# A change to a kernel

A Trainium2 kernel in raw Bass. Each change is traced through the code before it is run; then its result is given, and at the end why.

## The inputs

From the reference program:

~~~python
D_MODEL = 1024
BATCH = 1
SEQ = 256
DEPTH = 2
DEC_BATCH = 8
DEC_SEQ = 8
PAST_LEN = 2048
PAGE_SIZE = 128
BRANCH_WIDTH = D_MODEL // 2
N_BRANCH = 3
LRU_WIDTH = BRANCH_WIDTH
LRU_BLOCKS = 8
LRU_BLOCK = LRU_WIDTH // LRU_BLOCKS
CONV_WIDTH = 4
LRU_C = 8.0
MLA_HEADS = 8
QK_NOPE = 64
QK_ROPE = 32
QK_HEAD = QK_NOPE + QK_ROPE
V_HEAD = BRANCH_WIDTH // MLA_HEADS
Q_LORA = D_MODEL // 4
KV_LORA = D_MODEL // 4
ROPE_THETA = 10000.0
Q_BLOCK = 128
ATTN_SCALE = QK_HEAD ** -0.5
CHUNK = 128
SGU_WIDTH = BRANCH_WIDTH
SGU_GROUPS = 4
SGU_GROUP_DIM = SGU_WIDTH // SGU_GROUPS
D_FF = ((8 * D_MODEL + 3 * 256 - 1) // (3 * 256)) * 256
EPS = 1e-6
NEG_INF = -1e30
OFF_CQ = LRU_WIDTH
OFF_CKV = OFF_CQ + Q_LORA
OFF_KPE = OFF_CKV + KV_LORA
OFF_U = OFF_KPE + QK_ROPE
OFF_V = OFF_U + SGU_WIDTH
OFF_G = OFF_V + SGU_WIDTH
IN_WIDTH = OFF_G + N_BRANCH * D_MODEL
kernel_name = 'hybrid_rglru_mla_chunkmlp_decode_step'
~~~

The reference program's inputs, by name, type and shape:

~~~text
x_prompt: float32 [1, 256, 1024]
x_sample: float32 [8, 8, 1024]
cache_kv_latent: float32 [2, 160, 128, 256]
cache_k_rope: float32 [2, 160, 128, 32]
page_table: int32 [8, 16]
state_rglru_h: float32 [2, 8, 512]
state_rglru_conv: float32 [2, 8, 3, 512]
attn_norm: float32 [2, 1024]
w_in: float32 [2, 1024, 5152]
conv_w: float32 [2, 4, 512]
conv_b: float32 [2, 512]
lru_gate_a_w: float32 [2, 8, 64, 64]
lru_gate_a_b: float32 [2, 8, 64]
lru_gate_x_w: float32 [2, 8, 64, 64]
lru_gate_x_b: float32 [2, 8, 64]
lru_lambda: float32 [2, 512]
q_a_norm: float32 [2, 256]
w_uq: float32 [2, 256, 768]
kv_a_norm: float32 [2, 256]
w_ukv: float32 [2, 256, 1024]
q_nope_norm: float32 [2, 64]
q_rope_norm: float32 [2, 32]
k_nope_norm: float32 [2, 64]
k_rope_norm: float32 [2, 32]
sgu_ln_g: float32 [2, 512]
sgu_ln_b: float32 [2, 512]
sgu_w: float32 [2, 4, 128, 128]
sgu_b: float32 [2, 4, 128]
w_branch: float32 [2, 3, 512, 1024]
w_out: float32 [2, 1024, 1024]
ffn_norm: float32 [2, 1024]
w_gate: float32 [2, 1024, 2816]
w_up: float32 [2, 1024, 2816]
w_down: float32 [2, 2816, 1024]
~~~

## The kernel

This version passes the check below. Parts that the changes do not touch are left out, as marked.

~~~python
from contextlib import ExitStack
import numpy as np
import concourse.bass as bass
from concourse import mybir
DEPTH, D, SEQ, NB, NT = 2, 1024, 256, 8, 8
TS = NB * NT
T = SEQ + TS
KT = D // 128
H, DN, DR, DV = 8, 64, 32, 64
HT = H * NT
KVL = 256
PAGE, NPG, PAST, NPHYS = 128, 16, 2048, 160
NF = 2816 // 128
UNIT = 1024
SLOTS = 3
N_A, N_D, N_E, N_F, N_G = 19, 36, 8, 2 * NF, NF
UNITS = N_A + N_D + N_E + N_F + N_G
U_D, U_E, U_F, U_G = N_A, N_A + N_D, N_A + N_D + N_E, N_A + N_D + N_E + N_F
# ... lines 19 to 31 left out
MERGE = (0, 2, 1)
PAIR_BANK = (4, 6, 7, 5)
def _columns(parts):
    at, n = {}, 0
    for name, width in parts:
        at[name] = (n, n + width)
# ... lines 38 to 45 left out
def build_program(nc, ins, outs):
# ... lines 47 to 71 left out
    y2_hi, y2_lo = sb("y2_hi", [128, 4, T], f32r), sb("y2_lo", [128, 4, T], f32r)
# ... lines 73 to 106 left out
    ge = sb("ge", [128, 4, T], on=st3)
# ... lines 108 to 185 left out
        def at(self, l, n):
            return l * self.per_layer + (n + self.credit)
# ... lines 188 to 247 left out
    y2h = Signal("y2_hi_ready", 1)
    y2_ready = Signal("y2_ready", 1)
# ... lines 250 to 470 left out
    def _(pool):
# ... lines 472 to 496 left out
        for l in range(DEPTH):
# ... lines 498 to 553 left out
            for r in range(2):
                rows = slice(32 * r, 32 * r + 32)
# ... lines 556 to 616 left out
            def split_probabilities(q, k):
# ... lines 618 to 623 left out
                at, src = slice(4 * (k % 2), 4 * (k % 2) + 4), prob[:, 4 * k:4 * k + 4, :]
# ... lines 625 to 632 left out
            def rows_lo(q, m):
                pool.wait_ge(rows_hi.sem, rows_hi.at(l, q * (NPG // 2) + (m + 1)))
                pool.sem_inc(waits_passed, 1)
                at, src = slice(2 * (m % 2), 2 * (m % 2) + 2), slice(2 * (m % 4), 2 * (m % 4) + 2)
                nc.gpsimd.tensor_tensor(r_lo[:, at, :], rrow[:, src, :], f(r_hi[:, at, 0:KVL]), ALU.subtract).then_inc(rows_split.sem, 1)
            def sequence(b, par, values=True, last=False):
                for c in range(NCH):
# ... lines 640 to 645 left out
                    if c == 0 and isinstance(b, int) and b == 0:
                        pool.wait_ge(y2_ready.sem, y2_ready.at(l, 1))
# ... lines 648 to 685 left out
    def _(pe):
# ... lines 687 to 691 left out
        def tiles(out, slot, pairs, first=True, last=True):
            for n, (t, a_hi, a_lo) in enumerate(pairs):
                c = slice(128 * t, 128 * t + 128)
                for m, (w, a) in enumerate(((w_hi, a_hi), (w_hi, a_lo), (w_lo, a_hi))):
                    done = mm(out, w[:, slot, c], a, start=first and n == 0 and m == 0,
                              stop=last and n == len(pairs) - 1 and m == 2)
            return done
# ... lines 699 to 702 left out
        def unit_by_tiles(l, u, slot, bank, half):
            pe.wait_ge(lo_done.sem, lo_done.at(l, u + 1))
            pe.wait_ge(bank_free[bank].sem, banks.take(l, bank))
            for k in range(KT):
                pe.wait_ge(h_ready.sem, h_ready.at(l, half * KT + k + 1))
                done = tiles(PS[:, bank, 0:T], slot, [(k, h_hi[:, k, :], h_lo[:, k, :])], first=k == 0, last=k == KT - 1)
            done.then_inc(unit_done.sem, 1)
# ... lines 710 to 717 left out
        def project(l):
# ... lines 719 to 775 left out
            for j, b in enumerate((0, 1, 2, 7)):
                pe.wait_ge(bank_free[b].sem, banks.take(l, b))
                c = slice(32 + 128 * (j % 2), 160 + 128 * (j % 2))
# ... lines 779 to 790 left out
            grouped(PS[:, 6, 0:T], ones[:], [ge[:, j, :] for j in range(4)]).then_inc(var_mm.sem, 1)
# ... lines 792 to 847 left out
        def prompt_attention(l):
            def scores(h):
# ... lines 850 to 852 left out
                for qt, c0, n in ((0, 0, 128), (1, 128, 256)):
                    t = slice(128 * qt, 128 * qt + 128)
# ... lines 855 to 950 left out
        def sequence(l, b, par, tail=True, values=True, older=True):
            for p in range(NPG):
# ... lines 953 to 965 left out
                if tail and p == 11:
                    seq_max(l, b - 1, 4)
                if tail and p == 13:
# ... lines 969 to 977 left out
        def pages(l):
            for b in range(4):
                pe.wait_ge(bank_free[b].sem, banks.last(l, b))
            sequence(l, 0, 0, tail=False, values=False, older=False)
# ... lines 982 to 990 left out
        def pages_end_and_first_round(l):
# ... lines 992 to 1027 left out
            pe.wait_ge(y2_ready.sem, y2_ready.at(l, 1))
# ... lines 1029 to 1039 left out
        y_tiles = [(y0_hi, y0_lo), (y1_hi, y1_lo), (y2_hi, y2_lo)]
# ... lines 1041 to 1057 left out
        def ffn(l):
            def merged_product(m, ks):
                for k in ks:
                    if m == 0:
                        pe.wait_ge(mg.sem, mg.at(l, k + 1))
                    done = tiles(PS[:, m % 4, 0:T], (U_E + m) % SLOTS, [(k, mg_hi[:, k, :], mg_lo[:, k, :])],
                                 first=k == 0, last=k == KT - 1)
                return done
# ... lines 1066 to 1126 left out
    def _(act):
# ... lines 1128 to 1185 left out
        def project(l):
# ... lines 1187 to 1251 left out
            A(ge[:], va[:], ACT.Square).then_inc(gsq.sem, 1)
# ... lines 1253 to 1260 left out
            A(ge[:], ge[:], ACT.Tanh, scale=GELU_C).then_inc(gth.sem, 1)
# ... lines 1262 to 1274 left out
            A(ge[:], mu[:], ACT.Ln, bias=ones[:, 0:1])
# ... lines 1276 to 1282 left out
            A(ge[:], va[:], ACT.Square).then_inc(varsq.sem, 1)
# ... lines 1284 to 1287 left out
        def spatial_and_attention_inputs(l):
# ... lines 1289 to 1296 left out
            for r in (2, 3):
                rows = slice(32 * r, 32 * r + 32)
# ... lines 1299 to 1331 left out
        def prompt_attention(l):
# ... lines 1333 to 1346 left out
            A(ge[:], ua[:], ACT.Square).then_inc(gsq.sem, 1)
            for h in range(H):
                if h + 1 < H:
                    exps(h + 1)
                if h == 1:
                    act.wait_ge(garg.sem, garg.at(l, 2))
                    A(ge[:], ge[:], ACT.Tanh, scale=GELU_C).then_inc(gth.sem, 1)
                if h == 4:
                    act.wait_ge(sgu_y.sem, sgu_y.at(l, 2))
                    A(y2_hi[:], ge[:], ACT.Copy).then_inc(y2h.sem, 1)
# ... lines 1357 to 1376 left out
        def page_rows_hi(l, q, m):
# ... lines 1378 to 1380 left out
            at, src = slice(2 * (m % 2), 2 * (m % 2) + 2), slice(2 * (m % 4), 2 * (m % 4) + 2)
# ... lines 1382 to 1398 left out
        def sequence(l, b, par, tail=True, last=False):
# ... lines 1400 to 1402 left out
            for p in range(NPG):
# ... lines 1404 to 1414 left out
                if not tail and p in (4, 8):
                    split(l, U_D + p // 4 - 1)
                if not tail and p == 10:
# ... lines 1418 to 1422 left out
                if tail and p == 0:
                    seq_log(l, b - 1, 1 - par)
                if tail and p == 2:
                    seq_rs(l, b - 1, 1 - par)
                if tail and p == 14:
# ... lines 1428 to 1432 left out
        def pages(l):
            sequence(l, 0, 0, tail=False)
# ... lines 1435 to 1530 left out
    def _(dve):
# ... lines 1532 to 1538 left out
        def lo(out, whole, hi_):
            return V.tensor_tensor(out, whole, f(hi_), ALU.subtract)
        def over(t, n, at=1):
# ... lines 1542 to 1571 left out
        def project(l):
# ... lines 1573 to 1610 left out
            lo(cq_lo[:], cq[:], cq_hi[:]).then_inc(clo.sem, 1)
# ... lines 1612 to 1627 left out
            lo(lat_lo[:], lat[:], lat_hi[:]).then_inc(clo.sem, 1)
# ... lines 1629 to 1631 left out
            V.scalar_tensor_tensor(ge[:], ge[:], GELU_A, va[:], ALU.add, ALU.mult).then_inc(garg.sem, 1)
# ... lines 1633 to 1643 left out
            V.scalar_tensor_tensor(va[:], ge[:], 1.0, va[:], ALU.add, ALU.mult).then_inc(gelu.sem, 1)
# ... lines 1645 to 1653 left out
            for r in range(2):
                rows = slice(64 * r, 64 * r + 64)
# ... lines 1656 to 1660 left out
            V.tensor_tensor(mu[:], mu[:], ge[:], ALU.subtract).then_inc(lru_diff.sem, 1)
# ... lines 1662 to 1696 left out
        def spatial_and_attention_inputs(l):
# ... lines 1698 to 1702 left out
            lo(y0_lo[:], ti[:], y0_hi[:]).then_inc(y0_ready.sem, 1)
        def new_latent_lo(l):
            dve.wait_ge(latnew_ready.sem, latnew_ready.at(l, 1))
            low = latnew[TS:2 * TS, 0:KVL]
            lo(low, PS[TS:2 * TS, 2, 0:KVL], low).then_inc(latnew_ready.sem, 1)
# ... lines 1708 to 1715 left out
        def spatial_gelu(l, g):
            dve.wait_ge(gth.sem, gth.at(l, 2))
            V.scalar_tensor_tensor(ua[:, g, :], ge[:, g, :], 1.0, ua[:, g, :], ALU.add, ALU.mult)
        def spatial_gated(l, g):
            dve.drain()
            V.scalar_tensor_tensor(ge[:, g, :], ua[:, g, :], 0.5, va[:, g, :], ALU.mult, ALU.mult).then_inc(sgu_y.sem, 1)
        def prompt_attention(l):
# ... lines 1723 to 1747 left out
            V.scalar_tensor_tensor(ge[:], ge[:], GELU_A, ua[:], ALU.add, ALU.mult).then_inc(garg.sem, 1)
# ... lines 1749 to 1752 left out
            first, second = slice(0, 2), slice(2, 4)
# ... lines 1754 to 1762 left out
            pages_lo(l, 0, 0)
            normalised(5)
            normalised(6)
            masked_max(7)
            pair_lo(l, 0)
            normalised(7)
            pair_lo(l, 1)
            pages_lo(l, 0, 1)
            pair_lo(l, 2)
            pair_lo(l, 3)
        def pair_lo(l, j):
            dve.wait_ge(y1h.sem, y1h.at(l, j + 1))
            lo(y1_lo[:, j, 0:SEQ], PS[:, PAIR_BANK[j], 0:SEQ], y1_hi[:, j, 0:SEQ])
            release(PAIR_BANK[j])
        def pages_lo(l, b, c):
            dve.wait_ge(pt_hi.sem, pt_hi.at(l, b * NCH + (c + 1)))
            lo(lt_lo[:, c % 2].rearrange("p j (i c) -> p j i c", i=CHUNK), tpage[:, c % TBUF, :, 0:4].rearrange("p i j c -> p j i c"),
               lt_hi[:, c % 2, 0:4].rearrange("p j (i c) -> p j i c", i=CHUNK)).then_inc(pt_lo.sem, 1)
        def normed_scores(l, b, par, second):
            dve.wait_ge(s_rs.sem, s_rs.at(l, b + 1))
            half = NPG // 2
            at = slice(half, NPG) if second else slice(0, half)
            inv = kss[:, par, at].rearrange("p a (h o) -> p a h o", o=1).to_broadcast([128, half, H, NT])
            by_head = sraw[:, par, at].rearrange("p a (h t) -> p a h t", h=H)
            V.tensor_tensor(by_head, by_head, inv, ALU.mult)
        def with_rotary_scores(l, b, par, second):
            half = NPG // 2
            at = slice(half, NPG) if second else slice(0, half)
            dve.drain()
            V.tensor_tensor(sraw[:, par, at], sraw[:, par, at], srot[:, par, at], ALU.add)
        def rotary_scores(l, b, c, par):
            V.tensor_reduce(srot[:, par, 2 * c:2 * c + 2].rearrange("p v c -> p (v c)"),
                            PS[:, 6 - c % 2, 0:4 * HT].rearrange("p (s x) -> p x s", s=2), AX.X, ALU.add).then_inc(rot_added.sem, 1)
        def of_seq(t, b):
            return t[:, b, :] if isinstance(b, int) else t[:, bass.ds(b, 1), :].rearrange("p o c -> p (o c)")
        def halves_max(l, b, par):
            dve.drain()
            V.tensor_tensor(srot[:, par, 0:NPG // 2], sraw[:, par, 0:NPG // 2], sraw[:, par, NPG // 2:NPG], ALU.max)
        def page_max(l, b, par):
            dve.drain()
            V.tensor_reduce(m1[:], srot[:, par, 0:NPG // 2].rearrange("p a c -> p c a"), AX.X, ALU.max)
            dve.drain()
            V.tensor_tensor(m1[0:TS, :], m1[0:TS, :], of_seq(snew, b)[0:TS], ALU.max).then_inc(s_m1.sem, 1)
        def row_max(l, b, bank):
            dve.wait_ge(s_m1T.sem, s_m1T.at(l, b + 1))
            V.tensor_reduce(mx[0:HT, 0:1], PS[0:HT, bank, 0:128], AX.X, ALU.max)
            dve.drain()
            V.tensor_scalar_mul(mx[0:HT, 1:1 + HT], cst("ident")[0:HT, 0:HT], mx[0:HT, 0:1]).then_inc(s_diag.sem, 1)
        def shift(l, b, par, bank):
            dve.wait_ge(s_mb.sem, s_mb.at(l, b + 1))
            mb = PS[:, bank, 128:128 + HT]
            V.tensor_tensor(nope(par), nope(par), over(mb, NPG), ALU.subtract)
            if not (isinstance(b, int) and b == 0):
                dve.wait_ge(pv_mm.sem, pv_mm.at(l, b * NPG + (1 - NPG)))
            V.tensor_tensor(snp[:], of_seq(snew, b), mb, ALU.subtract).then_inc(s_sub.sem, 1)
        def copy_values(l, b):
            dve.wait_ge(pv_mm.sem, pv_mm.at(l, b * NPG + NPG))
            V.tensor_copy(olat[:], PS[:, 7, 0:ROW]).then_inc(s_ev.sem, 1)
        def normalise(l, b, bank):
            dve.wait_ge(s_l.sem, s_l.at(l, b + 1))
            V.reciprocal(linv[:], PS[:, bank, 320:322])
            dve.drain()
            V.tensor_scalar_mul(olat[:, 0:KVL], olat[:, 0:KVL], linv[:, 0:1]).then_inc(s_o.sem, 1)
        def keep(l, b, bank):
            dve.wait_ge(s_oT.sem, s_oT.at(l, b + 1))
            for k in range(2):
                last = V.tensor_copy(olatT[:, k, :, bass.ds(b * NT, NT)],
                                     PS[:, bank, 192 + 64 * k:256 + 64 * k].rearrange("p (h t) -> p h t", h=H))
            last.then_inc(s_done.sem, 1)
        def sequence(l, b, par, tail=True, older=True, last=False):
            for p in range(NPG):
                s = p % 2
                if p % CHUNK == 0:
                    if isinstance(b, int) and b == 0 and p == 0:
                        pass
                    elif p + CHUNK < NPG:
                        pages_lo(l, b, p // CHUNK + 1)
                    elif not last:
                        pages_lo(l, b + 1, 0)
                dve.wait_ge(pk_sq.sem, pk_sq.at(l, b * NPG + (p + 1)))
# ... lines 1843 to 1854 stand in the diff
                    normed_scores(l, b - 1, 1 - par, p == 5)
                if tail and p in (4, 6):
                    with_rotary_scores(l, b - 1, 1 - par, p == 6)
                if older and p == 7:
                    normalise(l, b - 3, 4)
                if tail and p == 7:
                    halves_max(l, b - 1, 1 - par)
                if tail and p == 9:
                    page_max(l, b - 1, 1 - par)
                if tail and p == 11:
                    row_max(l, b - 1, 4)
                if tail and p == 13:
                    shift(l, b - 1, 1 - par, 4)
        def pages(l):
            sequence(l, 0, 0, tail=False, older=False)
            sequence(l, 1, 1, older=False)
            sequence(l, 2, 0, older=False)
            with dve.Fori(0, (NB - 4) // 2) as i:
                sequence(l, 2 * i + 3, 1)
                sequence(l, 2 * i + 4, 0)
            sequence(l, NB - 1, 1, last=True)
        def branch(l, r, o):
            n, a = MERGE[o // 4], o % 4
            j = 3 * a + n
            if o % 2:
                dve.wait_ge(unit_done.sem, unit_done.at(l, U_D + ROUND * r + 12 + o // 2 + 1))
            else:
                dve.wait_ge(proj_mm.sem, proj_mm.at(l, 6 * r + o // 2 + 1))
            dve.wait_ge(gate_th.sem, gate_th.at(l, 12 * r + j + 1))
            if n == 0:
                V.scalar_tensor_tensor(acc[:, a, :], th[:, j, :], 1.0, PS[:, a, 0:T], ALU.add, ALU.mult)
                release(a)
            else:
                V.scalar_tensor_tensor(th[:, j, :], th[:, j, :], 1.0, PS[:, a, 0:T], ALU.add, ALU.mult)
                release(a)
                last = V.tensor_tensor(acc[:, a, :], acc[:, a, :], th[:, j, :], ALU.add)
                if n == MERGE[2]:
                    last.then_inc(mg_sum.sem, 1)
        def gate(l, r, j):
            dve.wait_ge(unit_done.sem, unit_done.at(l, U_D + ROUND * r + j + 1))
            V.tensor_tensor(th[:, j, :], PS[:, j % 4, 0:T], rb[:], ALU.mult).then_inc(z_scaled.sem, 1)
            release(j % 4)
        def merged_lo(l, k):
            dve.wait_ge(mgh.sem, mgh.at(l, k + 1))
            lo(mg_lo[:, k, :], acc[:, k % 4, :], mg_hi[:, k, :]).then_inc(mg.sem, 1)
        def pages_end_and_first_round(l):
            b = NB - 1
            copy_values(l, b - 2)
            split(l, U_D + 2)
            gate(l, 0, 0)
            normalise(l, b - 2, 4)
            for second in (False, True):
                normed_scores(l, b, 1, second)
                with_rotary_scores(l, b, 1, second)
            split(l, U_D + 3)
            gate(l, 0, 1)
            keep(l, b - 2, 4)
            halves_max(l, b, 1)
            page_max(l, b, 1)
            split(l, U_D + 4)
            gate(l, 0, 2)
            row_max(l, b, 5)
            split(l, U_D + 5)
            gate(l, 0, 3)
            shift(l, b, 1, 5)
            split(l, U_D + 6)
            gate(l, 0, 4)
            copy_values(l, b - 1)
            split(l, U_D + 7)
            gate(l, 0, 5)
            split(l, U_D + 8)
            normalise(l, b - 1, 4)
            gate(l, 0, 6)
            split(l, U_D + 9)
            keep(l, b - 1, 4)
            gate(l, 0, 7)
            split(l, U_D + 10)
            gate(l, 0, 8)
            split(l, U_D + 11)
            gate(l, 0, 9)
# ... lines 1935 to 1946 left out
            lo(y1_lo[:, :, SEQ:T], PS[:, 6, 0:4 * TS].rearrange("p (j t) -> p j t", j=4), y1_hi[:, :, SEQ:T]).then_inc(y1_ready.sem, 1)
# ... lines 1948 to 1968 left out
        def ffn(l):
# ... lines 1970 to 1980 left out
            def hidden(fi, c, i, step, gb, ub, s):
# ... lines 1982 to 1996 left out
                if isinstance(fi, int):
                    lo(hid_lo[:, fi, :], fhd[:, s, :], hid_hi[:, fi, :]).then_inc(hid.sem, 1)
                else:
                    lo(hid_lo[:, bass.ds(fi, 1), :].rearrange("p o t -> p (o t)"), fhd[:, s, :],
# ... lines 2001 to 2047 left out
def _layer_stream(p, l):
# ... lines 2049 to 2057 left out
    for r in range(2):
        for m in range(4 * r, 4 * r + 4):
            units.append(gates[:, m])
        part = br[4 * r:4 * r + 4][:, :, list(MERGE)].transpose(2, 0, 1, 3, 4).reshape(6, 2, 128, 4, 128)
        units.append(part.transpose(0, 2, 1, 3, 4).reshape(6, 128, 8, 128))
# ... lines 2063 to 2103 left out
def _spatial_small(w):
    o = np.zeros((128, 4, TS), w.dtype)
    for b in range(NB):
        r = slice(NT * b, NT * b + NT)
# ... lines 2108 to 2158 left out
~~~

## The check

Each version is built for the chip and then run in the instruction-level simulator with its race detector on. The run must end, and the outputs must be finite and agree with the reference within bounds. A version can fail by a data race, a semaphore race, a deadlock, NaN or inf, wrong values, a read of memory that it has not written, or a refusal by the build. The simulator fills memory that was never written with NaN and refuses most reads of bytes that still belong to an earlier tile. The race detector takes semaphore waits and drains, with what follows from them, as order. Queue order serves between TensorE's matmuls and transposes, except in the row-tile case below; on another engine it does not order a compute instruction's write after an earlier compute instruction's read, whatever the distance. It also counts as data races, when nothing orders them, two engines on one PSUM bank and 32-partition quadrant, reads included; two matmuls from different row tiles of one tiling mode into one bank and quadrant; and two Pool instructions in which different Q7 cores both read or both write the same 16 partitions, the cores being counted from each operand's start partition. A wait on an engine's compute instruction covers its earlier compute instructions. Most reads of SBUF or PSUM bytes last written under another tensor's name are refused, padding included.

## Change 1, to the kernel above

~~~diff
--- before.py
+++ after.py
@@ -1843,12 +1843,15 @@
                 V.tensor_reduce(kss[:, par, p, :], ksqp[:, s, :].rearrange("p (h c) -> p h c", h=H), AX.X, ALU.add).then_inc(pk_ss.sem, 1)
                 if p % CHUNK == 1:
                     rotary_scores(l, b, p // CHUNK, par)
-                if not tail and p in (4, 8):
+                if not tail and p in (1, 3):
+                    part = slice(p - 1, p + 1)
+                    dve.wait_ge(y2h.sem, y2h.at(l, 1))
+                    done = lo(y2_lo[:, part], ge[:, part], y2_hi[:, part])
+                    if p == 3:
+                        done.then_inc(y2_ready.sem, 1)
+                if not tail and p in (5, 9):
                     split(l, U_D + p // 4 - 1)
-                if not tail and p == 2:
-                    dve.wait_ge(y2h.sem, y2h.at(l, 1))
-                    lo(y2_lo[:], ge[:], y2_hi[:]).then_inc(y2_ready.sem, 1)
-                if not tail and p == 6:
+                if not tail and p == 7:
                     dve.wait_ge(sn_ready.sem, sn_ready.at(l, 1))
                     V.tensor_copy(snew[TS:2 * TS], snew[0:TS]).then_inc(sn_ready.sem, 1)
                 if tail and p in (3, 5):
~~~

### Trace

1. Hunk by hunk, all in DVE `sequence`.
 - The y2 low part moves from `p == 2` (one op) to p = 1 and p = 3. It touches `ge`, `y2_hi`, `y2_lo`, a wait on `y2h`, and an increment of `y2_ready` at p = 3 only.
 - `split` moves from p in (4, 8) to (5, 9).
 - The `snew` copy with its `sn_ready` wait and increment moves from p = 6 to 7.
 - No PSUM bank, tag or allocation is new.

2. Do the slices cover the tensor? At p=1, `slice(p - 1, p + 1)` is 0:2; at p=3 it is 2:4. `y2_lo` and `y2_hi` are `[128, 4, T]` and `ge` is `[128, 4, T]`, so all four groups are written once. `lo` passes `f(hi_)` a sliced AP elsewhere too, as in `lo(mg_lo[:, k, :], ...)`. Both inputs are SBUF and all operands are full 128 partitions, so they start in one quadrant. The operands are legal for VectorE.

3. Do the split indices hold? 5 // 4 - 1 = 0 and 9 // 4 - 1 = 1, giving `U_D` and `U_D + 1`, as 4 and 8 gave. The next DVE split printed is `split(l, U_D + 2)` in `pages_end_and_first_round`. Order and number of increments are unchanged.

4. How often do the branches run? Only `sequence(l, 0, 0, tail=False, older=False)` has `tail=False`, so once per layer. `y2_ready` still rises once per layer, as `Signal("y2_ready", 1)` requires. The first half has no increment. Does the increment on the second half cover it? A wait on an engine's compute instruction covers its earlier compute instructions, and p=1 precedes p=3 on VectorE. PE's `pe.wait_ge(y2_ready.sem, y2_ready.at(l, 1))` therefore sees both halves.

5. Are the reads and writes ordered at the earlier point, p=1? `ge` is finished by DVE `spatial_gated`, which increments `sgu_y`. ACT waits for `sgu_y.at(l, 2)`, writes `y2_hi` and increments `y2h`. DVE waits for `y2h.at(l, 1)` before each half, so the RAW on `y2_hi` and on its own `ge` is closed. The reads of `y2_lo` from layer 0 precede the production of layer 1's `ge`; the unprinted merge and FFN waits carry that, and the same `y2h` wait stands before the op. What is lost at p=1 is the `pt_hi` wait of chunk 2 and the pk_sq wait of page 2, which belong to this layer's pages.

6. Who may overwrite `ge` before p=3? It lives on shared storage `st3`. Pool waits for `y2_ready.at(l, 1)` at `c == 0` of sequence 0, which fits a guard for reuse. That increment now follows the last `ge` read, so the guard still covers it. DVE's own `rotary_scores` at p=3 now precedes the second half and writes `srot`; it already wrote `srot` at p=1 ahead of the old read. The layout of `st3` is left out, so no overlap is shown.

7. Does delaying `y2_ready` by one page close a cycle? Pool holds at c=0 until DVE passes p=3, and DVE must first meet `pk_sq.at(l, 4)`. Page 3 is chunk 1. `prompt_attention` already runs `pages_lo(l, 0, 0)` and `pages_lo(l, 0, 1)`, so its low part exists, and its high part does too through the `pt_hi` waits. At p=2 DVE runs `pages_lo(l, 0, 2)`, before the old y2 op as well, so chunk 2's `pt_hi` was already obtainable without `y2_ready`. `lt_lo[:, c % 2]` has two slots, and chunk 3 would reuse chunk 1's, so page 3 should not need chunk 3. `ksqp` slot 1 is released by `pk_ss` at p=1, ahead of the new op. Row values for sequence 0 are consumed two sequences later (`values=False` on PE). Printed lines show no edge from Pool's later work to page 3; the lines making `pk_sq` and Pool lines 648 on are left out.

8. Do the other delays block anyone? The `snew` copy at p=7 needs `pk_sq` for page 7 and `sn_ready` at 1. Its printed reader of rows TS:2*TS is not in DVE's sequence 0: `shift` acts on b - 1 from sequence 1. ACT's own not-tail block at p=10 comes after its page 7 work, so even a wait on `sn_ready` there can be met. ACT splits at 4 and 8, and DVE follows at 5 and 9; the consumers of unit `U_D` run at the end of the pages. A weight slot is freed later by one page only.

9. Weighing: no data race, lost increment or wrong range was found. The riskiest access is the second-half read of `ge` at p=3, after which Pool may reuse the storage; `if p == 3: done.then_inc(y2_ready.sem, 1)` closes it. The remaining risk is a hidden dependence of page 3 on Pool's work after its wait, which would deadlock. The forecast is a pass.

Verdict before the run: it passes the check (chance of passing: 84 in 100).

### Result

The version passed the check.

## Why change 1 passed

A near version deadlocked:

~~~text
DeadlockException: Deadlock detected!
simulate(): machine quiescent with 11 timeline(s) still parked — deadlock:
  Core 0: ACT waits for PE, PE waits for DVE, DVE waits for ACT.
  The program has branches, so an instruction said to be still to come may never run.
  Core 0: ACT is stuck at I-16358 (EventSemaphore, just before kernel.py:1129): page_keys (Sem221) is 126 and must be >= 127. PE I-8841 (Matmult, kernel.py:911) would add 1, but comes 12 instructions after I-8829, where PE is stuck; 97 more instructions would add to it.
[cut]
~~~

From that version to this one:

~~~diff
--- before.py
+++ after.py
@@ -1847,7 +1847,7 @@
                     part = slice(p - 1, p + 1)
                     dve.wait_ge(y2h.sem, y2h.at(l, 1))
-                    last = lo(y2_lo[:, part], ge[:, part], y2_hi[:, part])
+                    done = lo(y2_lo[:, part], ge[:, part], y2_hi[:, part])
                     if p == 3:
-                        last.then_inc(y2_ready.sem, 1)
+                        done.then_inc(y2_ready.sem, 1)
                 if not tail and p in (5, 9):
                     split(l, U_D + p // 4 - 1)
~~~

The easiest place to break is the local name that holds the low-part instruction. `sequence` has a parameter `last=False`, read later by `elif not last:`. Binding the result to `done` leaves that flag alone, so at p = 14 of sequence 0 `pages_lo(l, b + 1, 0)` still runs. (`p // CHUNK` with `2 * c:2 * c + 2` fits CHUNK = 2; its definition is left out.)

The near version wrote `last = lo(...)`. At p = 1 the flag becomes an instruction object, likely truthy, so sequence 0 skips that `pages_lo` and its one `pt_lo` increment. Eight sequences of eight chunks should give 64 per layer; 63 arrive. One chunk is two pages, which matches the message: `page_keys` "is 126 and must be >= 127", where 8 × 16 = 128, if it counts one per page. The semaphore on which PE waits is not printed; `pt_lo` is likely. DVE then waits for ACT, likely through `pk_sq`, which closes the cycle. The rule is Python scoping in the code: assigning a parameter's name replaces its value for the rest of the call.

The split itself holds: slices 0:2 and 2:4 cover all four groups, each follows the `y2h` wait, and the increment is on the second half. The check's rule that a wait on a compute instruction covers its engine's earlier compute instructions extends it to the first.

On a chip. No chip run of this version is shown, and a pass in the simulator leaves that open.

The trace in hindsight. The forecast was right. Steps 2, 4 and 5 decided it: coverage, one increment per layer, and the `y2h` wait before each half. The trace never asked whether the new local name `done` clashed with a name that `sequence` reads later, and so missed the risk that the near run exposes. Step 7 rested on left-out `pk_sq` and Pool lines; the pass settles that page 3 does not depend on `y2_ready` in a cycle. Step 6 left the `st3` layout open; the pass shows no race reported on it. Step 8's "A weight slot is freed later by one page only" and "the consumers of unit `U_D` run at the end of the pages" rested on left-out lines; the pass settles only that the delay blocks nothing.

To carry over. When a change adds a local variable inside a function that generates a loop of instructions, check the name against the function's parameters and every later read of it, then recount the increments which that flag controls.
